# Conv-branch layer norm, SiLU and spill of the hybrid layer: from one pass per column block to stages over all three blocks

A Trainium2 kernel in Tile, reviewed for correctness before it was run.

## The reference

~~~python
import jax, jax.numpy as jnp
from jax import lax
import numpy as np
D_MODEL = 1024
BATCH = 1
SEQ = 1024
DEPTH = 1
DEC_BATCH = 1
DEC_SEQ = 32
PAST_LEN = 512
CHUNK = 64
C_CONV = D_MODEL // 2
CONV_WIDTH = 31
N_HEADS = 8
HEAD_DIM = 64
D_ATTN = N_HEADS * HEAD_DIM
D_FF = 4 * D_MODEL
Q_BLOCK = 128
LN_EPS = 1e-5
ATTN_SCALE = HEAD_DIM ** -0.5
NEG_INF = -1e30
DN_ALPHA = (2 * DEPTH) ** 0.25
DN_BETA = (8 * DEPTH) ** -0.25
OFF_GLU = 0
OFF_Q = OFF_GLU + 2 * C_CONV
OFF_K = OFF_Q + D_ATTN
OFF_V = OFF_K + D_ATTN
OFF_F = OFF_V + D_ATTN
OFF_G = OFF_F + N_HEADS
D_IN = OFF_G + 2 * D_MODEL
kernel_name = "conformer_conv_fox_gated_hybrid_step"
def _layer_norm(x, g, b):
    xf = x.astype(jnp.float32)
    mu = jnp.mean(xf, axis=-1, keepdims=True)
    var = jnp.mean(jnp.square(xf - mu), axis=-1, keepdims=True)
    y = (xf - mu) * lax.rsqrt(var + LN_EPS) * g.astype(jnp.float32) + b.astype(jnp.float32)
    return y.astype(x.dtype)
def _in_proj(x, w_in, b_f):
    bsz, t, _ = x.shape
    p = jnp.einsum('btd,de->bte', x, w_in)
    u = p[..., OFF_GLU:OFF_GLU + C_CONV] * jax.nn.sigmoid(p[..., OFF_GLU + C_CONV:OFF_Q])
    q = p[..., OFF_Q:OFF_K].reshape(bsz, t, N_HEADS, HEAD_DIM)
    k = p[..., OFF_K:OFF_V].reshape(bsz, t, N_HEADS, HEAD_DIM)
    v = p[..., OFF_V:OFF_F].reshape(bsz, t, N_HEADS, HEAD_DIM)
    logf = jax.nn.log_sigmoid(p[..., OFF_F:OFF_G].astype(jnp.float32) + b_f.astype(jnp.float32))
    g_conv = jax.nn.sigmoid(p[..., OFF_G:OFF_G + D_MODEL])
    g_attn = jax.nn.sigmoid(p[..., OFF_G + D_MODEL:D_IN])
    return u, q, k, v, logf, g_conv, g_attn
def _conv_branch(u_ext, w_dw, b_dw, ln_g, ln_b, w_out):
    y = lax.conv_general_dilated(
        u_ext, w_dw[:, None, :].astype(u_ext.dtype), window_strides=(1,), padding='VALID',
        dimension_numbers=('NWC', 'WIO', 'NWC'), feature_group_count=C_CONV)
    y = jax.nn.silu(_layer_norm(y + b_dw, ln_g, ln_b))
    return jnp.einsum('btc,cd->btd', y, w_out)
def _fox_attend(q, k, v, cq, ck, q_pos, k_pos):
    s = jnp.einsum('bqhd,bkhd->bhqk', q, k).astype(jnp.float32) * ATTN_SCALE
    bias = jnp.swapaxes(cq, 1, 2)[:, :, :, None] - jnp.swapaxes(ck, 1, 2)[:, :, None, :]
    mask = k_pos[None, :] <= q_pos[:, None]
    s = jnp.where(mask, s + bias, NEG_INF)
    p = jax.nn.softmax(s, axis=-1)
    return jnp.einsum('bhqk,bkhd->bqhd', p.astype(v.dtype), v)
def _fox_prompt(q, k, v, logf):
    bsz, t = q.shape[:2]
    c = jnp.cumsum(logf, axis=1)
    k_pos = jnp.arange(t)
    def block(i):
        start = i * Q_BLOCK
        qb = lax.dynamic_slice_in_dim(q, start, Q_BLOCK, axis=1)
        cb = lax.dynamic_slice_in_dim(c, start, Q_BLOCK, axis=1)
        return _fox_attend(qb, k, v, cb, c, start + jnp.arange(Q_BLOCK), k_pos)
    o = lax.map(block, jnp.arange(t // Q_BLOCK))
    return jnp.moveaxis(o, 0, 1).reshape(bsz, t, D_ATTN)
def _fox_sample(q, k, v, logf, cache_k, cache_v, cache_logf):
    bsz, t = q.shape[:2]
    past = cache_k.shape[1]
    k_all = jnp.concatenate([cache_k, k], axis=1)
    v_all = jnp.concatenate([cache_v, v], axis=1)
    c = jnp.cumsum(jnp.concatenate([cache_logf.astype(jnp.float32), logf], axis=1), axis=1)
    o = _fox_attend(q, k_all, v_all, c[:, past:], c, past + jnp.arange(t), jnp.arange(past + t))
    return o.reshape(bsz, t, D_ATTN)
def _tail(x, y_conv, o_attn, g_conv, g_attn, w_attn_out, w_o, ln1_g, ln1_b, w_up, w_down, ln2_g, ln2_b):
    y_attn = jnp.einsum('bte,ed->btd', o_attn, w_attn_out)
    mix = jnp.einsum('btd,de->bte', g_conv * y_conv + g_attn * y_attn, w_o)
    x1 = _layer_norm(DN_ALPHA * x + mix, ln1_g, ln1_b)
    h = jnp.square(jax.nn.relu(jnp.einsum('btd,df->btf', x1, w_up)))
    return _layer_norm(DN_ALPHA * x1 + jnp.einsum('btf,fd->btd', h, w_down), ln2_g, ln2_b)
def setup_inputs(seed: int = 0) -> dict:
    key = jax.random.key(seed)
    ks = jax.random.split(key, 24)
    f32 = jnp.float32
    def nrm(k, shape, scale):
        return jax.random.normal(k, shape, f32) * scale
    return {
        "x_prompt": nrm(ks[0], (BATCH, SEQ, D_MODEL), 1.0),
        "x_sample": nrm(ks[1], (DEC_BATCH, DEC_SEQ, D_MODEL), 1.0),
        "cache_conv": nrm(ks[2], (DEPTH, DEC_BATCH, CONV_WIDTH - 1, C_CONV), 0.5),
        "cache_k": nrm(ks[3], (DEPTH, DEC_BATCH, PAST_LEN, N_HEADS, HEAD_DIM), 1.0),
        "cache_v": nrm(ks[4], (DEPTH, DEC_BATCH, PAST_LEN, N_HEADS, HEAD_DIM), 1.0),
        "cache_logf": jax.nn.log_sigmoid(3.0 + nrm(ks[5], (DEPTH, DEC_BATCH, PAST_LEN, N_HEADS), 1.0)),
        "w_in": nrm(ks[6], (DEPTH, D_MODEL, D_IN), D_MODEL ** -0.5),
        "b_f": 3.0 + nrm(ks[7], (DEPTH, N_HEADS), 0.5),
        "w_dw": nrm(ks[8], (DEPTH, CONV_WIDTH, C_CONV), CONV_WIDTH ** -0.5),
        "b_dw": nrm(ks[9], (DEPTH, C_CONV), 0.02),
        "ln_conv_g": 1.0 + nrm(ks[10], (DEPTH, C_CONV), 0.02),
        "ln_conv_b": nrm(ks[11], (DEPTH, C_CONV), 0.02),
        "w_conv_out": nrm(ks[12], (DEPTH, C_CONV, D_MODEL), C_CONV ** -0.5),
        "w_attn_out": nrm(ks[13], (DEPTH, D_ATTN, D_MODEL), D_ATTN ** -0.5),
        "w_o": nrm(ks[14], (DEPTH, D_MODEL, D_MODEL), DN_BETA * D_MODEL ** -0.5),
        "ln1_g": 1.0 + nrm(ks[15], (DEPTH, D_MODEL), 0.02),
        "ln1_b": nrm(ks[16], (DEPTH, D_MODEL), 0.02),
        "w_up": nrm(ks[17], (DEPTH, D_MODEL, D_FF), D_MODEL ** -0.5),
        "w_down": nrm(ks[18], (DEPTH, D_FF, D_MODEL), DN_BETA * D_FF ** -0.5),
        "ln2_g": 1.0 + nrm(ks[19], (DEPTH, D_MODEL), 0.02),
        "ln2_b": nrm(ks[20], (DEPTH, D_MODEL), 0.02),
    }
def reference(x_prompt, x_sample, cache_conv, cache_k, cache_v, cache_logf,
              w_in, b_f, w_dw, b_dw, ln_conv_g, ln_conv_b, w_conv_out, w_attn_out, w_o,
              ln1_g, ln1_b, w_up, w_down, ln2_g, ln2_b):
    xp, xs = x_prompt, x_sample
    conv_p, k_p, v_p, lf_p = [], [], [], []
    conv_s, k_s, v_s, lf_s = [], [], [], []
    hist = CONV_WIDTH - 1
    for l in range(DEPTH):
        u, q, k, v, logf, gc, ga = _in_proj(xp, w_in[l], b_f[l])
        u_ext = jnp.pad(u, ((0, 0), (hist, 0), (0, 0)))
        y_conv = _conv_branch(u_ext, w_dw[l], b_dw[l], ln_conv_g[l], ln_conv_b[l], w_conv_out[l])
        o_attn = _fox_prompt(q, k, v, logf)
        xp = _tail(xp, y_conv, o_attn, gc, ga, w_attn_out[l], w_o[l],
                   ln1_g[l], ln1_b[l], w_up[l], w_down[l], ln2_g[l], ln2_b[l])
        conv_p.append(u_ext[:, -hist:])
        k_p.append(k)
        v_p.append(v)
        lf_p.append(logf)
        u, q, k, v, logf, gc, ga = _in_proj(xs, w_in[l], b_f[l])
        u_ext = jnp.concatenate([cache_conv[l].astype(u.dtype), u], axis=1)
        y_conv = _conv_branch(u_ext, w_dw[l], b_dw[l], ln_conv_g[l], ln_conv_b[l], w_conv_out[l])
        o_attn = _fox_sample(q, k, v, logf, cache_k[l], cache_v[l], cache_logf[l])
        xs = _tail(xs, y_conv, o_attn, gc, ga, w_attn_out[l], w_o[l],
                   ln1_g[l], ln1_b[l], w_up[l], w_down[l], ln2_g[l], ln2_b[l])
        conv_s.append(u_ext[:, -hist:])
        k_s.append(k)
        v_s.append(v)
        lf_s.append(logf)
    return (xp, xs,
            jnp.stack(conv_p), jnp.stack(k_p), jnp.stack(v_p), jnp.stack(lf_p),
            jnp.stack(conv_s), jnp.stack(k_s), jnp.stack(v_s), jnp.stack(lf_s))
_drawn_inputs = setup_inputs
def setup_inputs(seed=0):
    import zlib
    import numpy as np
    out = dict(_drawn_inputs(seed))
    spreads = {}
    factors = {'cache_logf': 54.624,
     'b_dw': 8.0,
     'ln_conv_g': 23.718,
     'ln_conv_b': 24.564,
     'ln1_g': 2.745,
     'ln1_b': 2.741,
     'ln2_g': 8.194,
     'ln2_b': 8.374,
     'cache_k': 3.655}
    for name, (base, spread) in spreads.items():
        noise = np.random.default_rng([zlib.crc32(name.encode()), seed]).standard_normal(out[name].shape)
        drawn = base * np.exp(spread * noise) if base else spread * noise
        out[name] = __import__('jax').numpy.asarray(drawn.astype(out[name].dtype))
    for name, factor in factors.items():
        out[name] = (out[name] * factor).astype(out[name].dtype)
    return out
~~~

## The kernel before

This version passed the check below.

Parts that the change does not touch are left out, as marked.

~~~python
from itertools import chain
from contextlib import ExitStack, contextmanager
import numpy as np
import concourse.bass as bass
from concourse import mybir
from concourse._compat import with_exitstack
F32 = mybir.dt.float32
F32R = mybir.dt.float32r
BF16 = mybir.dt.bfloat16
AF = mybir.ActivationFunctionType
ALU = mybir.AluOpType
AX = mybir.AxisListType
PSUM = bass.MemoryType.PSUM
P = 128
D = 1024
SEQ = 1024
DEC = 32
T = SEQ + DEC
NCH = 3
CH = T // NCH
PAST = 512
NKS = PAST + DEC
C_CONV = 512
WID = 31
HIST = WID - 1
H = 8
DH = 64
D_FF = 4096
EPS = 1e-5
ALPHA = 2.0 ** 0.25
BIG = 1e30
KD = D // P
NJ = C_CONV // P
UE = HIST + SEQ + HIST + DEC
NC = SEQ + HIST + DEC
CC = NC // 3
NT = SEQ // P
FB = 4
NFB = D_FF // P // FB
RW = 1040
VW = 260
RB = 4
RAWB = 4
GA = 6
Q0 = 16
HB = 5
BIAS = 0
LAG = 1000
YM = 2
XB = 4
SLACK = 0
WARM = 19
MARGIN = 3000.0
GB = 2
ROWS = range(NT)
MUS = "n2"
SBIAS = 0
VBIAS = 1000
RBIAS = 1000
KM = 3
PSUB = (0, 2)
SPOOL = (4, 5)
RSUB = (3, 4, 5, 6, 7)
RDVE = ((0, 1), (2,))
TAIL = (352, 352, 352)
UPS = {0: ((0, CH), (CH, 2 * CH)), 2: ((2 * CH, T),)}
PRM = {}
NPRM = 0
# ... lines 69 to 72 left out
class Issue:
# ... lines 74 to 108 left out
    def service(self):
        self.always()
        groups = set()
        for s in list(self.background):
            if s[2] in groups:
                continue
            while s[1] is not None and self.due(s[1]) <= self.t["pe"]:
                s[1] = next(s[0], None)
            if s[1] is None:
                self.background.remove(s)
            else:
# ... lines 120 to 124 left out
    def finish(self, last):
        for s in list(self.background):
            if last in self.background and s[2] == last[2]:
                while s[1] is not None:
                    s[1] = next(s[0], None)
                self.background.remove(s)
# ... lines 131 to 134 left out
    def drain(self):
        while self.background:
            s = min(self.background, key=lambda s: max(self.due(s[1]), self.t["dve"] + SLACK))
            s[1] = next(s[0], None)
            if s[1] is None:
                self.background.remove(s)
    def pick(self, n, bias=0.0):
        pool, dve = (max(self.t[e], self.t["pe"] - 500) for e in ("pool", "dve"))
        return "pool" if pool + n * 1.97 + 150 + bias < dve + n * 1.01 + 80 else "dve"
    def step(self, force=False):
        while self.filler:
            f = self.filler[0]
            if f[1] is not None and not force and self.due(f[1]) > self.t["pe"]:
                return False
            more = next(f[0], False)
            if more is False:
                self.filler.pop(0)
            else:
                f[1] = more
                self.service()
                return True
        return False
    def fill(self, *need):
# ... lines 158 to 168 left out
    def dma(self, out, in_):
        self.run("dma", max(450, Issue.size(out) * out.shape[0] * 4 / 360), [out], [in_])
        out, in_ = (t.bitcast(F32) if t.dtype == F32R else t for t in (out, in_))
        self.nc.sync.dma_start(out, in_)
    def mm(self, ps, w, x, start, stop):
        n = self.size(ps)
        self.run("pe", max(107, n / 2.36) if x.dtype != F32 else max(430, n * 1.71), [ps], [w, x])
        self.nc.tensor.matmul(ps, lhsT=w, rhs=x, start=start, stop=stop)
    def tr(self, ps, x, ident):
        self.run("pe", 107, [ps], [x])
        self.nc.tensor.transpose(ps, x, ident)
    def act(self, out, in_, func, bias=None, **kw):
        aps = [] if bias is None else [bias]
        self.run("act", self.size(in_) * 0.81 + (62 if self.psum(in_) else 103) + 93 * len(aps),
                 [out] + [v for k, v in kw.items() if k == "accum_out"], [in_] + aps)
        if bias is not None:
            kw["bias"] = bias
        self.nc.scalar.activation(out, in_, func, **kw)
    def cp(self, out, in_):
        self.run("dve", self.size(in_) * (1.01 if self.psum(in_) else 0.51) + 80, [out], [in_])
        self.nc.vector.tensor_copy(out, in_)
    def tt(self, out, a, b, op, eng="dve"):
        n = self.size(out)
        self.run(eng, n * 1.01 + 80 if eng == "dve" else n * 1.97 + 150, [out], [a, b])
        (self.nc.vector if eng == "dve" else self.nc.gpsimd).tensor_tensor(out, a, b, op)
    def ts(self, out, a, s1, s2, *ops):
        self.run("dve", self.size(out) * (1.01 if self.psum(a) else 0.51) + 130, [out], [a])
        self.nc.vector.tensor_scalar(out, a, s1, s2, *ops)
    def stt(self, out, a, s, b, op0, op1):
        self.run("dve", self.size(out) * 1.01 + 140, [out], [a, b])
        self.nc.vector.scalar_tensor_tensor(out, a, s, b, op0, op1)
    def recip(self, out, in_):
        self.run("dve", self.size(out) * 6.05 + 80, [out], [in_])
        self.nc.vector.reciprocal(out, in_)
class Slots:
    def __init__(self, issue, pool):
        self.issue, self.pool, self.used = issue, pool, {}
    def tile(self, shape, dtype, name, tag=None, bufs=1):
        if tag is None:
            return self.pool.tile(shape, dtype, name=name)
        t = self.pool.tile(shape, dtype, name=name, tag=tag, bufs=bufs)
# ... lines 210 to 219 left out
def hybrid_layer(ctx: ExitStack, tc, io):
    nc = tc.nc
    I = Issue(nc)
    dma, mm, act, cp, tt, ts, stt = I.dma, I.mm, I.act, I.cp, I.tt, I.ts, I.stt
    ADD, SUB, MUL, MAX, MIN = ALU.add, ALU.subtract, ALU.mult, ALU.max, ALU.min
    @contextmanager
    def pool(name, **kw):
        with tc.tile_pool(name=name, bufs=1, reuse_waits="tile", **kw) as p:
            yield Slots(I, p)
    ctx.enter_context(tc.manual_schedule(engines={mybir.EngineType.PE, mybir.EngineType.DVE, mybir.EngineType.Activation, mybir.EngineType.Pool}))
    const = ctx.enter_context(pool("const"))
    ring = ctx.enter_context(pool("ring"))
    chunks = [slice(c * CH, (c + 1) * CH) for c in range(NCH)]
    qk_s = {n: tc.dram_tile([H * DH, T], F32, name=f"{n}_s") for n in ("qh", "ql", "kh", "kl")}
    v_s = tc.dram_tile([H, P, NT, P], F32, name="v_s")
    vn_s = tc.dram_tile([H, DEC, P], F32, name="vn_s")
    c_s = tc.dram_tile([4, P, P], F32, name="c_s")
    g_s = tc.dram_tile([16, P, T], F32, name="g_s")
    s_s = [tc.dram_tile([NJ, P, T], F32, name=f"s{i}_s") for i in range(2)]
    up_s = [[tc.dram_tile([P, D], F32, name=f"up{i}{j}_s") for j in range(2)] for i in range(FB)]
    o_s = [tc.dram_tile([H * DH, T], F32, name=f"o{i}_s") for i in range(2)]
    ident = const.tile([P, P], F32, name="ident")
    prm = const.tile([P, NPRM], F32, name="prm")
    eps = const.tile([P, 1], F32, name="eps")
    nc.gpsimd.memset(eps, EPS)
    tiny = const.tile([P, 1], F32, name="tiny")
    act(tiny, eps, AF.Sigmoid)
    def par(name, j):
        return prm[:, PRM[name] + j:PRM[name] + j + 1]
    plan = [io["w_in"][m] for j in range(NJ) for m in (NJ + j, j)]
    plan += [io["w_v"][half, g] for half in range(2) for g in range(2)]
    plan += [io["w_in"][m + j] for j in range(4) for m in (8, 12)]
# ... lines 252 to 257 left out
    class Weights:
        def __init__(self):
            self.raw, self.parts, self.taken, self.done, self.halves = [], [], 0, 0, 0
            self.engine = "dve"
        def load(self):
            i = len(self.raw)
            self.raw.append(ring.tile([P, RW // 2], F32, tag="raw", bufs=RAWB, name=f"raw{i}"))
# ... lines 265 to 267 left out
        def split(self):
            i = self.halves
            self.halves += 1
            if i % 2 == 0:
                self.parts.append([ring.tile([P, RW], F32R, tag=x, bufs=RB, name=f"{x}{i // 2}") for x in ("whi", "wlo")])
            n = plan[i // 2].shape[1] // 2
            hi, lo = (t[:, i % 2 * n:(i % 2 + 1) * n] for t in self.parts[-1])
            raw = self.raw[i][:, :n]
            act(hi, raw, AF.Copy)
            tt(lo, raw, f32(hi), SUB, self.engine)
        def ahead(self):
            while len(self.raw) < min(2 * len(plan), self.halves + RAWB):
                self.load()
            while self.halves < min(len(self.raw), 2 * (self.done + RB)) and \
                    I.ready(self.raw[self.halves]) <= I.t["pe"]:
                self.split()
# ... lines 284 to 293 left out
            return self.parts[i]
        def drop(self):
            self.done += 1
    W = Weights()
    I.always = W.ahead
    def mm3(ps, terms, late=False, low=False):
        order = [(0, i, j) for i in range(len(terms)) for j in range(3)]
        if late:
            order.sort(key=lambda o: o[2] == 2)
        if low:
            order.sort(key=lambda o: o[2] == 1)
        n = len(order)
        for s, (_, i, j) in enumerate(order):
            wh, wl, xh, xl = terms[i]
            mm(ps, wl if j == 2 else wh, xl if j == 1 else xh, s == 0, s == n - 1)
            if s % (8 if low else 6) == (7 if low else 5) and s < n - 1:
                yield False
        yield True
    def dense(ps, terms, late=False):
        for _ in mm3(ps, terms, late):
            I.service()
    def total(pl, src, tag, n, engs):
        part = {}
        for s, e in zip(src, engs):
            if e not in part:
                part[e] = [s, None]
            elif part[e][1] is None:
                a = pl.tile([P, n], F32, tag=f"lns_{e}", bufs=1, name=f"lns_{e}_{tag}")
                tt(a, part[e][0], s, ADD, e)
                part[e][1] = a
            else:
                tt(part[e][1], part[e][1], s, ADD, e)
        a = part["dve"][1]
        if "pool" in part:
            tt(a, a, part["pool"][1], ADD)
        return a
    def norm_rows(pl, psl, tiles, mean, tag, n, s, engs, done):
        yield (MARGIN, [s])
        mu = psl(f"mu_{tag}")[:, :n]
        mm(mu, mean, s, True, True)
        sq = []
        for i, t in enumerate(tiles):
            tt(t, t, mu, SUB)
            q = pl.tile([P, n], F32, tag="lnsq", bufs=len(tiles), name=f"sq{i}_{tag}")
            act(q, t, AF.Square)
            sq.append(q)
        s = total(pl, sq, f"v{tag}", n, engs)
        yield (MARGIN, [s])
        var = psl(f"var_{tag}")[:, :n]
        mm(var, mean, s, True, True)
        rstd = pl.tile([P, n], F32, tag="lnrstd", bufs=1, name=f"rstd_{tag}")
        act(rstd, var, AF.Sqrt, bias=eps)
        I.recip(rstd, rstd)
        yield from done(rstd)
    xp = ctx.enter_context(pool("x"))
    def row(i, name, dtype=F32R):
        return xp.tile([P, T], dtype, tag=f"x{i}", bufs=1, name=name)
    xh = [row(k, f"xh{k}") for k in range(KD)]
    xl = [row(KD + k, f"xl{k}") for k in range(KD)]
    def on_x(w, c, rows=None):
        return [(col(w[0], k), col(w[1], k), xh[k][:, chunks[c]], xl[k][:, chunks[c]]) for k in range(KD)]
    def gates(tiles, banks, staging, tag, bufs, xh_read=None):
        for m in tiles:
            w = W.take()
            split = xh_read is not None and m == tiles[-1]
            parts = {}
            for c in range(NCH):
                if c not in parts:
                    two = range(c, NCH) if split and c == NCH - 2 else (c,)
                    for b in two:
                        ps = banks(f"g{m}_{b}")[:, :CH]
                        parts[b] = ps, mm3(ps, on_x(w, b), low=len(two) > 1)
                    if len(two) > 1:
                        for b in two:
                            for _ in range(2):
                                next(parts[b][1])
                                yield None
                        xh_read()
                ps, steps = parts[c]
                for last in steps:
                    if not last:
                        yield None
                g = staging.tile([P, CH], F32, tag=tag, bufs=bufs, name=f"gt{m}_{c}")
                act(g, ps, AF.Copy)
                dma(g_s[m, :, chunks[c]], g)
                if c == NCH - 1:
                    W.drop()
                yield None
    with pool("conv") as pv_, pool("a") as pa, pool("pa", space=PSUM) as psa:
        num = [0]
        def bank(name):
            num[0] += 1
            return psa.tile([P, 512], F32, tag="acc", bufs=8, name=f"ps_{name}_{num[0]}")
        def x_stream():
            raw = []
            def issue():
                i = len(raw)
                if i < 4 * NCH:
                    r = pa.tile([P, 2, CH], F32, tag="xr", bufs=XB, name=f"xr{i}")
# ... lines 393 to 403 left out
            for i in range(4 * NCH):
                if i == 1:
                    W.split()
                    W.load()
                    W.load()
                yield [raw[i]]
                cs = chunks[i // 4]
                for n in range(2):
                    k = 2 * (i % 4) + n
                    act(xh[k][:, cs], raw[i][:, n, :], AF.Copy)
                    tt(xl[k][:, cs], raw[i][:, n, :], f32(xh[k][:, cs]), SUB)
                xin.append(i)
                for _ in range((0, 1, 1, 2)[i] if i < 4 else 1):
                    issue()
        warm = pa.tile([P, 256], BF16, name="warm")
        nc.vector.memset(warm, 1.0)
        ps = bank("warm")[:, :256]
        for _ in range(WARM):
            nc.tensor.matmul(ps, lhsT=warm[:, :P], rhs=warm, start=True, stop=True)
        xin = []
        xs = I.add(x_stream(), "x")
        def need_x(pieces):
            while len(xin) < pieces:
                xs[1] = next(xs[0], None)
        need_x(4)
        ones = pa.tile([P, P], F32, name="ones")
        nc.gpsimd.memset(ones, 1.0)
        mean_c = pv_.tile([P, P], F32, name="mean_c")
        nc.gpsimd.memset(mean_c, 1.0 / C_CONV)
        mean_d = const.tile([P, P], F32, name="mean_d")
        nc.gpsimd.memset(mean_d, 1.0 / D)
        zt = pa.tile([P, 9, H], F32, name="zt")
        nc.gpsimd.memset(zt, 0.0)
        cum = pa.tile([P, 16, H], F32, name="cum")
        nc.gpsimd.memset(cum, 0.0)
        u = [pv_.tile([P, UE], F32, name=f"u{j}") for j in range(NJ)]
        ca = [pv_.tile([P, NC], F32, name=f"ca{j}") for j in range(NJ)]
        lfs = pa.tile([P, 5, H], F32, name="lfs")
        cst = pa.tile([P, 2 * P + DEC], F32, name="cst")
        tri = cst[:, 0:P]
        bfs = const.tile([P, 2 * P + DEC], BF16, name="bfs")
        ident_b, mask_b, mask_s = bfs[:, 0:P], bfs[:, P:2 * P], bfs[:, 2 * P:]
        def small_loads():
            dma(prm, io["prm"])
            for j in range(NJ):
                nc.gpsimd.memset(u[j][:, 0:HIST], 0.0)
                dma(u[j][:, HIST + SEQ:HIST + SEQ + HIST], io["cache_conv"][:, j, :])
            dma(ident, io["cst"][:, 0:P])
            dma(cst, io["cst"][:, P:])
            dma(lfs[:, 0:4, :], io["cache_logf"])
        sig, glu_w = {}, {}
        def glu(kind, j, c):
            ps = bank(f"glu{kind}{j}")[:, :CH]
            if (kind, j) not in glu_w:
                glu_w[kind, j] = W.take()
            dense(ps, on_x(glu_w[kind, j], c), late=(kind, j, c) == ("b", 0, 0))
            if kind == "b":
                sig[j, c] = pa.tile([P, CH], F32, tag="sig", bufs=4, name=f"sig{j}_{c}")
                act(sig[j, c], ps, AF.Sigmoid)
            elif c < 2:
                tt(u[j][:, HIST + c * CH:HIST + (c + 1) * CH], ps, sig[j, c], MUL)
            else:
                e = SEQ - 2 * CH
                tt(u[j][:, HIST + 2 * CH:HIST + SEQ], ps[:, :e], sig[j, c][:, :e], MUL)
                tt(u[j][:, UE - DEC:UE], ps[:, e:], sig[j, c][:, e:], MUL)
                dma(io["conv_p"][:, j, :], u[j][:, SEQ:SEQ + HIST])
                dma(io["conv_d"][:, j, :], u[j][:, UE - HIST:UE])
        def conv():
            for j in range(NJ):
                w = [par("w_dw", j * WID + t) for t in range(WID)]
                yield [u[j]]
                ts(ca[j], u[j][:, 0:NC], w[0], par("b_dw", j), MUL, ADD)
                for t in range(1, WID):
                    yield ("dve", 1500)
                    stt(ca[j], u[j][:, t:t + NC], w[t], ca[j], MUL, ADD)
            for c in range(3):
                cs = slice(c * CC, (c + 1) * CC)
                tiles = [ca[j][:, cs] for j in range(NJ)]
                s = total(pv_, tiles, f"m{c}", CC, ("dve",) * 4)
                def done(rstd, c=c, cs=cs, tiles=tiles):
                    for j, y in enumerate(tiles):
                        yield ("dve", 1500)
                        stt(y, y, par("lcg", j), rstd, MUL, MUL)
                        sg = pv_.tile([P, CC], F32, tag="csig", bufs=2, name=f"csig{c}_{j}")
                        act(sg, y, AF.Sigmoid, bias=par("lcb", j))
                        stt(y, y, par("lcb", j), sg, ADD, MUL)
                        if j == 0:
                            hi, lo = (pv_.tile([P, NJ, CC], F32R, tag=x, bufs=1, name=f"{x}{c}") for x in ("csh", "csl"))
                        act(hi[:, j, :], y, AF.Copy)
                        tt(lo[:, j, :], y, f32(hi[:, j, :]), SUB)
                    for dst, src in ((s_s[0], hi), (s_s[1], lo)):
                        dst = dst.rearrange("j p t -> p j t")
                        if c < 2:
                            dma(dst[:, :, cs], src)
                        else:
                            e = SEQ - 2 * CC
                            dma(dst[:, :, 2 * CC:SEQ], src[:, :, :e])
                            dma(dst[:, :, SEQ:T], src[:, :, CC - DEC:])
                yield from norm_rows(pv_, bank, tiles, mean_c, f"c{c}", CC, s,
                                     ("dve",) * 4, done)
        logf = pa.tile([P, 9, H], F32, name="logf")
        def forget():
            yield [zt, cst, ident]
            cp(bfs[:, 0:P], ident)
            cp(bfs[:, P:2 * P + DEC], cst[:, P:2 * P + DEC])
            z, e, den, s, s2, q, mz = (pa.tile([P, 9, H], F32, name=n) for n in ("z", "e", "den", "s", "s2", "q", "mz"))
            bf = prm[:, PRM["bf"]:PRM["bf"] + H]
            tt(z, zt, bf.unsqueeze(1).to_broadcast([P, 9, H]), ADD)
            stt(e, z, -1.0, z, MUL, MAX)
            act(e, e, AF.Exp, scale=-1.0)
            yield [e]
            ts(den, e, 2.0, None, ADD)
            I.recip(den, den)
            tt(s, e, den, MUL)
            tt(s2, s, s, MUL)
            ts(q, s2, 1.0 / 17, None, MUL)
            for n in (15, 13, 11, 9, 7, 5, 3):
                stt(q, q, 1.0 / n, s2, ADD, MUL)
            stt(q, q, 1.0, s, ADD, MUL)
            ts(mz, z, 0.0, None, MIN)
            stt(logf, q, -2.0, mz, MUL, ADD)
            dma(io["logf"], logf)
            cp(lfs[:, 4, :], logf[:, 8, :])
            yield (MARGIN, [logf, lfs])
            for src, nt, at in ((logf, 8, 0), (lfs, 5, 8)):
                ps = bank("cum")[:, :128]
                r = src[:, 0:nt, :].rearrange("p t h -> p (t h)")
                mm(ps[:, 0:nt * H], tri, r, True, True)
                mm(ps[:, 64:64 + nt * H], ones, r, True, True)
                pre = pa.tile([P, 9, H], F32, name=f"pre{at}")
                nc.vector.memset(pre[:, 0, :], 0.0)
                for t in range(nt - 1):
                    tt(pre[:, t + 1, :], ps[:, 64 + t * H:64 + (t + 1) * H], pre[:, t, :], ADD)
                tt(cum[:, at:at + nt, :], ps[:, 0:nt * H].rearrange("p (t h) -> p t h", h=H), pre[:, 0:nt, :], ADD)
            yield (MARGIN, [cum])
            ps = bank("cumt")[:, :P]
            I.tr(ps, cum.rearrange("p t h -> p (t h)"), ident)
            crow = pa.tile([P, 4, P], F32R, name="crow")
            act(crow[:, 0, :], ps, AF.Copy)
            tt(crow[:, 1, :], ps, f32(crow[:, 0, :]), SUB)
            act(crow[:, 2:4, :], f32(crow[:, 0:2, :]), AF.Copy, scale=-1.0)
            dma(c_s.rearrange("s r i -> r s i"), crow)
        for c in range(NCH):
# ... lines 547 to 549 left out
            for j in range(2):
                for kind in "ba":
                    glu(kind, j, c)
                    if c == NCH - 1:
                        W.drop()
                if c == NCH - 1 and j == 0:
                    I.add(conv(), "conv")
        for j in range(2, NJ):
            for kind in "ba":
                for c in range(NCH):
                    glu(kind, j, c)
                W.drop()
        for half in range(2):
            ws = [W.take() for g in range(2)]
            for t in range(9):
                tk = slice(t * P, (t + 1) * P) if t < 8 else slice(T - P, T)
                ps = bank("v")[:, :VW]
                terms = []
                for k in range(KD):
                    wh, wl = (w[:, (k % 4) * VW:(k % 4 + 1) * VW] for w in ws[k // 4])
                    terms.append((xh[k][:, tk], xl[k][:, tk], wh, wl))
                dense(ps, terms)
                r = P if t < 8 else DEC
                ps = ps[P - r:P, :]
                v32 = pa.tile([P, 256], F32, tag="v32", bufs=2, name=f"v32_{half}_{t}")
                act(v32[:r], ps[:, 0:256], AF.Copy)
                act(zt[0:r, t, 4 * half:4 * half + 4], ps[:, 256:VW], AF.Copy)
                vs = pa.tile([P, 4, P], F32R, tag="vs", bufs=2, name=f"vs_{half}_{t}")
                vv = v32[:r].rearrange("p (h d) -> p h d", h=4)
                cp(vs[:r, :, 0:DH], vv)
                tt(vs[:r, :, DH:P], vv, f32(vs[:r, :, 0:DH]), SUB)
                hs = slice(4 * half, 4 * half + 4)
                if t < 8:
                    dma(io["v"][t * P:(t + 1) * P, half * 256:(half + 1) * 256], v32)
                    dma(v_s[hs, :, t, :].rearrange("h p e -> p h e"), vs)
                else:
                    dma(io["v"][SEQ:T, half * 256:(half + 1) * 256], v32[:r])
                    dma(vn_s[hs, :, :].rearrange("h p e -> p h e"), vs[:r])
            W.drop()
            W.drop()
        I.add(forget(), "forget")
        for m in range(4):
            for name in "qk":
                w = W.take()
                for c in range(NCH):
                    ps = bank(name)[:, :CH]
                    dense(ps, on_x(w, c))
                    a = pa.tile([P, CH], F32, tag="qk32", bufs=2, name=f"{name}32_{m}_{c}")
                    act(a, ps, AF.Copy, scale=-0.125 if name == "q" else 1.0)
                    hi = pa.tile([P, CH], F32R, tag="qkh", bufs=2, name=f"{name}h_{m}_{c}")
                    cp(hi, a)
                    lo = pa.tile([P, CH], F32R, tag="qkl", bufs=2, name=f"{name}l_{m}_{c}")
                    tt(lo, a, f32(hi), SUB)
                    rows = slice(m * P, (m + 1) * P)
                    if name == "k":
                        dma(io["k"][rows, chunks[c]], a)
                    dma(qk_s[name + "h"][rows, chunks[c]], hi)
                    dma(qk_s[name + "l"][rows, chunks[c]], lo)
                W.drop()
        for _ in gates(range(GA), bank, pa, "sig", 4):
            I.service()
        I.flush()
    yr = {t: [] for t in ("sh", "sl", "oh", "ol")}
    yw, yc, folded = [], [], []
    def load_o(k, new=None):
        for i, t in enumerate(("oh", "ol")):
            yr[t].append(new(f"y{t}{k}") if new else row(8 + 3 * i + k, f"y{t}{k}"))
            dma(yr[t][k], o_s[i][k * P:(k + 1) * P, :])
    def y_terms(b, m, c):
        w = yw[m]
        return [(col(w[0], 4 * b + k), col(w[1], 4 * b + k), h[:, chunks[c]], l[:, chunks[c]])
                for k, (h, l) in enumerate(zip(yr["so"[b] + "h"], yr["so"[b] + "l"]))]
    W.engine = "pool"
    with pool("b") as pb, pool("pb", space=PSUM) as psb:
        k2s, q2s = [], []
        for i in range(2):
            k2 = pb.tile([P, 2 * NKS], F32R, name=f"k2_{i}")
            nc.vector.memset(f32(k2[DH:P, :]), 1.0)
            q2 = pb.tile([P, SEQ], F32R, name=f"q2_{i}")
            nc.gpsimd.memset(f32(q2[DH:P, :]), 0.0)
            dma(q2[DH:DH + 2, :], k2[DH:DH + 2, 0:SEQ])
            k2s.append(k2)
            q2s.append(q2)
        sq = [pb.tile([P, 2 * (P + DEC)], F32R, name=f"sq{i}") for i in range(2)]
        sqv = [t.rearrange("p (n x) -> p n x", n=2)[:, :, 0:DEC] for t in sq]
        sq1, sq2 = ([t[:, 0:P], t[:, P:2 * P]] for t in sq)
        for t in sq:
            nc.gpsimd.memset(f32(t), 0.0)
        dma(sqv[1][DH:DH + 2], k2s[0][DH:DH + 2, 0:2 * DEC].rearrange("p (n x) -> p n x", n=2))
        crows = [c_s[2 * i:2 * i + 2].rearrange("s (t h) i -> h s t i", h=H) for i in range(2)]
        new = slice(SEQ, T)
        def bbank(name):
            return psb.tile([P, 512], F32, tag="acc", bufs=2, name="ps_" + name)
        def load_s():
            for i, t in enumerate(("sh", "sl")):
                for k in range(4):
                    yr[t].append(row(4 * i + k, f"y{t}{k}"))
            for cs in chunks:
                for k in range(4):
                    for i, t in enumerate(("sh", "sl")):
                        dma(yr[t][k][:, cs], s_s[i][k, :, cs])
        def early():
            for k in range(min(3, len(folded) // 2)):
                load_o(k)
            for m in range(YM):
                yw.append(W.take())
                yc.append(row(14 + m, f"yc{m}", F32))
                for c in range(NCH):
                    terms = y_terms(0, m, c)
                    yield [t for t4 in terms for t in t4]
                    ps = bbank(f"yc{m}_{c}")[:, :CH]
                    for last in mm3(ps, terms):
                        if not last:
                            yield None
                    act(yc[m][:, chunks[c]], ps, AF.Copy)
                    yield None
        I.filler.append([gates(range(GA, 16), bbank, pb, "g", GB, load_s), None])
        I.filler.append([early(), None])
        def load_head(h, i):
            hr = slice(h * DH, (h + 1) * DH)
            k1 = pb.tile([P, 2 * NKS], F32R, tag="k1", bufs=2, name=f"k1_{h}")
            q1 = pb.tile([P, SEQ], F32R, tag="q1", bufs=2, name=f"q1_{h}")
            k2, q2 = k2s[i % 2], q2s[h % 2]
            v = pb.tile([P, 10, P], F32R, tag="v", bufs=2, name=f"v_{h}")
            dma(k1[0:DH, 0:SEQ], qk_s["kh"][hr, 0:SEQ])
            dma(k1[DH:P, 0:SEQ], qk_s["kh"][hr, 0:SEQ])
            dma(q1[0:DH], qk_s["qh"][hr, 0:SEQ])
            dma(q1[DH:P], qk_s["ql"][hr, 0:SEQ])
            dma(k2[0:DH, 0:SEQ], qk_s["kl"][hr, 0:SEQ])
            dma(k2[DH:DH + 2, 0:SEQ].rearrange("s (t i) -> s t i", i=P), crows[0][h, :, 0:NT, :])
            dma(q2[0:DH], qk_s["qh"][hr, 0:SEQ])
            dma(q2[DH + 2:DH + 4, :].rearrange("s (t i) -> s t i", i=P), crows[1][h, :, 0:NT, :])
            dma(v[:, 0:NT, :], v_s[h])
            return k1, k2, q1, q2, v
        def load_cached(g, i):
            k1 = pb.tile([P, 2 * NKS], F32R, tag="k1", bufs=2, name=f"sk1_{g}")
            k2 = k2s[i % 2]
            v = pb.tile([P, 10, P], F32R, tag="v", bufs=2, name=f"sv_{g}")
            hs, hr = slice(2 * g, 2 * g + 2), slice(2 * g * DH, 2 * (g + 1) * DH)
            def heads(t):
                return t.rearrange("p (n x) -> p n x", n=2)
# ... lines 691 to 704 left out
            raw = pb.tile([P, 2, PAST], F32, tag="ckr", bufs=1, name=f"ckr{g}")
            dma(raw, io["cache_k"][hs].rearrange("h p t -> p h t"))
            rv = pb.tile([P, 2, 4, DH], F32, tag="cvr", bufs=1, name=f"cvr{g}")
# ... lines 708 to 730 left out
        def softmax_a(ps, n, tag):
            mn = pb.tile([P, 1], F32, tag="mn", bufs=4, name=f"mn_{tag}")
            I.run("dve", n * 1.01 + 80, [mn], [ps])
            nc.vector.tensor_reduce(mn, ps, axis=AX.X, op=MIN)
            p = pb.tile([P, SEQ], F32, tag="p", bufs=3, name=f"p_{tag}")[:, :n]
            rs = pb.tile([P, 1], F32, tag="rs", bufs=4, name=f"rs_{tag}")
# ... lines 737 to 741 left out
        def fold(pv, n, tag, outs, parts=1):
            a, b = (pb.tile([DH, 256], F32, tag=x, bufs=1, name=f"{x}_{tag}")[:, :parts * n] for x in ("oa", "ob"))
# ... lines 744 to 749 left out
            oh = pb.tile([DH, 256], F32R, tag="oh", bufs=2, name=f"oh_{tag}")[:, :n]
            I.run("pool", n * 3.0 + 120, [oh], [a])
            nc.gpsimd.tensor_copy(oh, a)
            ol = pb.tile([DH, 256], F32R, tag="ol", bufs=2, name=f"ol_{tag}")[:, :n]
# ... lines 754 to 757 left out
        class Rows:
            def __init__(self, ops, h, r, pair):
                self.ops, self.h, self.r, self.pair, self.n = ops, h, r, pair, (r + 1) * P
            def scores(self):
                k1, k2, q1, q2, _ = self.ops
                n, tag = self.n, f"{self.h}_{self.r}"
                ps = psb.tile([P, SEQ], F32, tag="s", bufs=2, name=f"ps_s_{tag}")
# ... lines 765 to 777 left out
            def turn(self):
                b = self.r % 2
                self.rest = []
                for g in range(0, self.r + 1, 4):
                    if len(self.pair) <= g // 4:
                        nm = f"{self.h}_{self.r}_{g}"
                        self.pair.append([pb.tile([P, 4, 256], F32R, tag=x, bufs=3, name=x + nm) for x in ("th", "tl")])
                    m = min(g + 4, self.r + 1) - g
                    pt = psb.tile([P, 4, P], F32, tag="tr", bufs=2, name=f"ps_tr_{self.h}_{self.r}_{g}")
# ... lines 787 to 792 left out
            def values(self):
# ... lines 794 to 798 left out
                pv = psb.tile([P, 512], F32, tag="tr", bufs=2, name=f"ps_pv{h}_{j}")
# ... lines 800 to 807 left out
        class Stream:
            def __init__(self, ops, g):
                self.ops, self.g = ops, g
            def scores(self):
                k1, k2, q1, q2, _ = self.ops
                I.flush("cached")
                ps = psb.tile([P, SEQ], F32, tag="s", bufs=2, name=f"ps_ss{self.g}")
# ... lines 815 to 826 left out
            def turn(self):
                g, p = self.g, self.p
                t = pb.tile([P, 4, 256], F32R, tag="th", bufs=3, name=f"sth{g}").rearrange("p k (s x) -> p s k x", s=2)
                self.t = [t[:, 0, kt, :] for kt in range(4)] + [t[:, 1, 0, :]]
                self.rest = []
                for dst, k0, k1 in ((t[:, 0], 0, 4), (t[:, 1, 0:1], 4, 5)):
                    pt = psb.tile([P, 4, P], F32, tag="tr", bufs=2, name=f"ps_str{g}_{k0}")
# ... lines 834 to 841 left out
            def values(self):
                g, v = self.g, self.ops[4]
                I.fill(v, *self.t)
                pv = psb.tile([P, 512], F32, tag="tr", bufs=2, name=f"ps_spv{g}")
# ... lines 846 to 895 left out
    def cbank(name, tag="acc", bufs=5):
        num[0] += 1
        return psc.tile([P, 512], F32, tag=tag, bufs=bufs, name=f"ps_{name}_{num[0]}")
    def big(name):
        return (pc.tile([P, KD, CH], F32R, tag="xmh", bufs=3, name=name + "h"),
                pc.tile([P, KD, CH], F32R, tag="xml", bufs=3, name=name + "l"))
    with pool("y") as py:
        for k in range(len(yr["oh"]), 4):
            load_o(k, (lambda n: py.tile([P, T], F32R, name=n)) if k == 3 else None)
# ... lines 905 to 910 left out
        def load_g(m, c):
            for b in range(2):
                g = py.tile([P, CH], F32, tag=f"g{b}", bufs=6, name=f"yg{b}_{m}_{c}")
# ... lines 914 to 944 left out
    LNW = max(CH, *TAIL)
    acc = [row(m, f"acc{m}", F32) for m in range(KD)]
    def run_sum(cs, m, s, tag, eng="dve"):
# ... lines 948 to 950 left out
        if m == 1:
            s = pc2.tile([P, LNW], F32, tag="lnsum", bufs=2, name=f"lnsum_{tag}")[:, :cs.stop - cs.start]
# ... lines 953 to 957 left out
    def squares(sq, t, total, nth, n, tag):
        m = len(sq)
        q = pc2.tile([P, LNW], F32, tag=f"lnsq{nth % 2}", bufs=3, name=f"lnsq{m}_{tag}")[:, :n]
        act(q, t, AF.Square)
        sq.append(q)
        if m == 2:
            total = pc2.tile([P, LNW], F32, tag="lnvar", bufs=2, name=f"lnvar_{tag}")[:, :n]
# ... lines 965 to 967 left out
        return total
    def mean(ps, parts):
        for i, a in enumerate(parts):
            mm(ps, mean_d, a, i == 0, i == len(parts) - 1)
# ... lines 972 to 974 left out
    def norm_steps(cs, tag, s, emit, need, nth):
# ... lines 976 to 983 left out
        if tag >= MUS:
            mus = pc2.tile([P, LNW], F32, tag="xr", bufs=3, name=f"lnmu_{tag}")[:, :n]
# ... lines 986 to 995 left out
        rstd = pc2.tile([P, LNW], F32, tag="lnrstd", bufs=2, name=f"rstd_{tag}")[:, :n]
# ... lines 997 to 1003 left out
    def load_x(i):
        if i < NCH * KD:
            xrs.append(pc2.tile([P, LNW], F32, tag="xr", bufs=3, name=f"xr2_{i}")[:, :CH])
# ... lines 1007 to 1010 left out
    for c in range(NCH):
# ... lines 1012 to 1022 left out
        xt.append(xc)
        def emit(m, rstd, tiles, xc=xc):
            stt(tiles[m], tiles[m], par("l1g", m), rstd, MUL, MUL)
            for m in range(max(m - 1, 0), m if m < KD - 1 else KD):
# ... lines 1027 to 1031 left out
    with pool("h") as ph:
        hidden = []
        def up(i, cs):
# ... lines 1035 to 1039 left out
            r = ph.tile([P, CH], F32, tag="r", bufs=2, name=f"r{fb}_{i}_{cs.start}")[:, :n]
# ... lines 1041 to 1064 left out
        for fb in range(NFB):
# ... lines 1066 to 1071 left out
            for i, c in order:
                f = fb * FB + i
                if len(ws) == i:
# ... lines 1075 to 1078 left out
                    hs.append([row(8 + 2 * (f % HB) + n, f"{x}{f}") if f % HB < 4 else
                               ph.tile([P, T], F32R, tag=x, bufs=HB - 4, name=f"{x}{f}") for n, x in enumerate(("hh", "hl"))])
# ... lines 1081 to 1098 left out
        def output(cs, new=False):
            n = cs.stop - cs.start
            if new:
                out = [f32(pc.tile([P, KD, CH], F32R, tag=x, bufs=3, name=f"out{x}"))[:, :4, :n] for x in ("xmh", "xml")]
            def emit(m, rstd, tiles):
                t = tiles[m]
                o = out[m // 4][:, m % 4, :] if new else t
# ... lines 1106 to 1118 left out
        for i, cs in enumerate(tail):
# ... lines 1120 to 1135 left out
            if i == 0:
                for j in range(FB):
                    k = pc.tile([P, KD, CH], F32R, tag=("xmh", "xml")[j % 2], bufs=3, name=f"keep{j}").rearrange("p k t -> p (k t)")
# ... lines 1139 to 1145 left out
        def spare(name):
            return pc2.tile([P, LNW], F32, tag="xr", bufs=3, name=name)[:, :n]
# ... lines 1148 to 1188 left out
        rstd = pc2.tile([P, LNW], F32, tag="lnrstd", bufs=2, name="rstd_last")[:, :n]
# ... lines 1190 to 1196 left out
_OUTS = [("y", (KD, P, T)), ("conv_p", (P, NJ, HIST)), ("conv_d", (P, NJ, HIST)), ("k", (H * DH, T)),
# ... lines 1198 to 1232 left out
def kernel(**inputs):
# ... lines 1234 to 1238 left out
    for name, a in _laid_out(inputs).items():
        arrays[f"in_{name}_dram"] = a
        io[name] = nc.dram_tensor(f"in_{name}_dram", a.shape, F32, kind="ExternalInput").ap()
    for name, shape in _OUTS:
        io[name] = nc.dram_tensor(f"out_{name}_dram", shape, F32, kind="ExternalOutput").ap()
# ... lines 1244 to 1260 left out
~~~

## The change

The layer norm after the depthwise convolution ran block by block, so DVE, PE and ScalarE waited on one another through each block's chain of sum, mean, variance and reciprocal. The new code runs each stage over all three 362-column blocks before the next: sums, then means and squares, then variances and square roots, then reciprocals. The scale, sigmoid, SiLU and high/low split become twelve pieces in a software pipeline, where one piece's sigmoid overlaps the finish of the piece before it. Each finished piece goes to the DRAM spill by itself instead of four at a time.

~~~diff
--- before.py
+++ after.py
@@ -311,41 +311,8 @@
         yield True
     def dense(ps, terms, late=False):
         for _ in mm3(ps, terms, late):
             I.service()
-    def total(pl, src, tag, n, engs):
-        part = {}
-        for s, e in zip(src, engs):
-            if e not in part:
-                part[e] = [s, None]
-            elif part[e][1] is None:
-                a = pl.tile([P, n], F32, tag=f"lns_{e}", bufs=1, name=f"lns_{e}_{tag}")
-                tt(a, part[e][0], s, ADD, e)
-                part[e][1] = a
-            else:
-                tt(part[e][1], part[e][1], s, ADD, e)
-        a = part["dve"][1]
-        if "pool" in part:
-            tt(a, a, part["pool"][1], ADD)
-        return a
-    def norm_rows(pl, psl, tiles, mean, tag, n, s, engs, done):
-        yield (MARGIN, [s])
-        mu = psl(f"mu_{tag}")[:, :n]
-        mm(mu, mean, s, True, True)
-        sq = []
-        for i, t in enumerate(tiles):
-            tt(t, t, mu, SUB)
-            q = pl.tile([P, n], F32, tag="lnsq", bufs=len(tiles), name=f"sq{i}_{tag}")
-            act(q, t, AF.Square)
-            sq.append(q)
-        s = total(pl, sq, f"v{tag}", n, engs)
-        yield (MARGIN, [s])
-        var = psl(f"var_{tag}")[:, :n]
-        mm(var, mean, s, True, True)
-        rstd = pl.tile([P, n], F32, tag="lnrstd", bufs=1, name=f"rstd_{tag}")
-        act(rstd, var, AF.Sqrt, bias=eps)
-        I.recip(rstd, rstd)
-        yield from done(rstd)
     xp = ctx.enter_context(pool("x"))
     def row(i, name, dtype=F32R):
         return xp.tile([P, T], dtype, tag=f"x{i}", bufs=1, name=name)
     xh = [row(k, f"xh{k}") for k in range(KD)]
@@ -475,33 +442,63 @@
                 ts(ca[j], u[j][:, 0:NC], w[0], par("b_dw", j), MUL, ADD)
                 for t in range(1, WID):
                     yield ("dve", 1500)
                     stt(ca[j], u[j][:, t:t + NC], w[t], ca[j], MUL, ADD)
+            blocks = [slice(c * CC, (c + 1) * CC) for c in range(3)]
+            tiles = [[ca[j][:, cs] for j in range(NJ)] for cs in blocks]
+            def summed(kind, c, src):
+                a = pv_.tile([P, CC], F32, tag="lns", bufs=3, name=f"lns_{kind}{c}")
+                tt(a, src[0], src[1], ADD)
+                for t in src[2:]:
+                    tt(a, a, t, ADD)
+                return a
+            sums, rstds = [], []
             for c in range(3):
-                cs = slice(c * CC, (c + 1) * CC)
-                tiles = [ca[j][:, cs] for j in range(NJ)]
-                s = total(pv_, tiles, f"m{c}", CC, ("dve",) * 4)
-                def done(rstd, c=c, cs=cs, tiles=tiles):
-                    for j, y in enumerate(tiles):
-                        yield ("dve", 1500)
-                        stt(y, y, par("lcg", j), rstd, MUL, MUL)
-                        sg = pv_.tile([P, CC], F32, tag="csig", bufs=2, name=f"csig{c}_{j}")
-                        act(sg, y, AF.Sigmoid, bias=par("lcb", j))
-                        stt(y, y, par("lcb", j), sg, ADD, MUL)
-                        if j == 0:
-                            hi, lo = (pv_.tile([P, NJ, CC], F32R, tag=x, bufs=1, name=f"{x}{c}") for x in ("csh", "csl"))
-                        act(hi[:, j, :], y, AF.Copy)
-                        tt(lo[:, j, :], y, f32(hi[:, j, :]), SUB)
-                    for dst, src in ((s_s[0], hi), (s_s[1], lo)):
-                        dst = dst.rearrange("j p t -> p j t")
+                sums.append(summed("m", c, tiles[c]))
+                yield ("dve", 1500)
+            for c in range(3):
+                yield (MARGIN, [sums[c]])
+                mu = bank(f"mu_c{c}")[:, :CC]
+                mm(mu, mean_c, sums[c], True, True)
+                sq = []
+                for i, t in enumerate(tiles[c]):
+                    tt(t, t, mu, SUB)
+                    sq.append(pv_.tile([P, CC], F32, tag="lnsq", bufs=4, name=f"sq{i}_c{c}"))
+                    act(sq[-1], t, AF.Square)
+                sums[c] = summed("v", c, sq)
+            for c in range(3):
+                yield (MARGIN, [sums[c]])
+                var = bank(f"var_c{c}")[:, :CC]
+                mm(var, mean_c, sums[c], True, True)
+                rstds.append(pv_.tile([P, CC], F32, tag="lnrstd", bufs=3, name=f"rstd_c{c}"))
+                act(rstds[-1], var, AF.Sqrt, bias=eps)
+            for r in rstds:
+                yield ("dve", 1500)
+                I.recip(r, r)
+            pieces = [(c, j) for c in range(3) for j in range(NJ)]
+            late = None
+            for piece in pieces + [None]:
+                yield ("dve", 1500)
+                if piece:
+                    c, j = piece
+                    y = tiles[c][j]
+                    stt(y, y, par("lcg", j), rstds[c], MUL, MUL)
+                    sg = pv_.tile([P, CC], F32, tag="csig", bufs=2, name=f"csig{c}_{j}")
+                    act(sg, y, AF.Sigmoid, bias=par("lcb", j))
+                if late:
+                    c, j, y, s = late
+                    stt(y, y, par("lcb", j), s, ADD, MUL)
+                    hi, lo = (pv_.tile([P, CC], F32R, tag=x, bufs=4, name=f"{x}{c}_{j}") for x in ("csh", "csl"))
+                    act(hi, y, AF.Copy)
+                    tt(lo, y, f32(hi), SUB)
+                    for dst, src in ((s_s[0][j], hi), (s_s[1][j], lo)):
                         if c < 2:
-                            dma(dst[:, :, cs], src)
+                            dma(dst[:, blocks[c]], src)
                         else:
                             e = SEQ - 2 * CC
-                            dma(dst[:, :, 2 * CC:SEQ], src[:, :, :e])
-                            dma(dst[:, :, SEQ:T], src[:, :, CC - DEC:])
-                yield from norm_rows(pv_, bank, tiles, mean_c, f"c{c}", CC, s,
-                                     ("dve",) * 4, done)
+                            dma(dst[:, 2 * CC:SEQ], src[:, :e])
+                            dma(dst[:, SEQ:T], src[:, CC - DEC:])
+                late = (*piece, y, sg) if piece else None
         logf = pa.tile([P, 9, H], F32, name="logf")
         def forget():
             yield [zt, cst, ident]
             cp(bfs[:, 0:P], ident)
~~~

## The check

The check is the build for the chip, then a run in the instruction-level simulator with its race detector on. The run must end, and the outputs must be finite and agree with the reference within bounds. The ways it can end:

A. it passes
B. a data race: two accesses to the same memory (SBUF, PSUM or DRAM) that nothing orders, a PSUM bank conflict among them
C. a semaphore race: a wait that different increments can meet, or an increment or clear that is not ordered with a wait and can change what the wait sees
D. deadlock or hang: instructions wait on each other for ever, whether the build finds the cycle, the simulator stops, or the run times out
E. NaN or inf turns up in an output or on the way
F. wrong values: finite, but they differ from the reference by more than the check allows
G. a read of memory that was never written or still holds another tile's data, or an access out of bounds
H. the build refuses the kernel: no space, an operand or instruction that the hardware rules do not allow, or a check of the builder such as low-precision accumulation
I. the chip stops the program with an error

## The review, before the run

**SBUF space (first risk).** The `conv` and `a` pools are open together, on top of `const`, `ring` and `x`. Bytes per partition, with `CC` = 1086/3 = 362, so 1448 per block tile:
- `const` is about 2.3 K.
- `ring` is 4·2080 + 8·4160 = 41,600.
- `x` is 16·4224 = 67,584.
- `a` is 39,552: `xr` 11,264, `sig` 5,632, the three `qk` tags 8,448, `vs` and `v32` 6,144, and the rest small.
- `conv` before is 58,912: `u` 17,856, `ca` 17,376, `lnsq` 5,792, `csig` 2,896, `csh`/`csl` 11,584, `lns_dve` and `lnrstd` 1,448 each, `mean_c` 512.

The total before is about 209,960.

The change keeps `csh`/`csl` level, since four `[P, CC]` slots equal one `[P, NJ, CC]`. It raises the sums to `tag="lns", bufs=3` and the reciprocals to `tag="lnrstd", bufs=3`. That adds four tiles, or 5,792 bytes, for a total of about 215,750.

The Trainium skill's "SBUF — State Buffer" page leaves about 208 KiB of each partition, 212,992 bytes, after the descriptor scratch. The old version fitted with about 3,000 to spare; the new one is about 2,760 over.

The other phases support that ceiling. The `b` phase sums to about 210,090 and the `h` phase to about 211,460. Both sit just under it, and the code reuses `xr` and `xmh` slots to stay there. The lines that construct `nc` are not shown, so a smaller scratch cannot be excluded.

**The pipelined tail (wrong if it builds).** Each trip sets `y = tiles[c][j]` for the current piece. Then `c, j, y, s = late` rebinds `y` to the previous piece, and `late = (*piece, y, sg)` stores that rebound `y`.
- Trip 0 has no `late`, so it stores `(0, 0, y00, sg00)`.
- Trip 1 finishes `y00` and stores `(0, 1, y00, sg01)`.
- Trip 2 applies `lcb` of j=1 and `sg01` to `y00` again and writes the result to `s_s[..][1]`.

The tile therefore stays `y00` for all twelve finishes, and eleven of twelve spilled pieces are wrong. Values stay finite because each pass adds a bias and multiplies by a sigmoid. With `ln_conv_g` scaled by about 24, the error in the layer outputs is far beyond any bound. Only the tile is mixed up: `c`, `j` and `sg` survive because `*piece` and `s` are separate names.

**Slots and order, checked safe.**
- `lns`: m0..m2 fill three slots. v0 takes m0's slot after `mm(mu, mean_c, sums[c], ...)` has read it, and likewise for v1 and v2.
- `lnsq`, bufs=4: the next block's squares come after `summed("v", c, sq)` has read the old ones.
- `lnrstd`: three tiles in three slots, no reuse.
- `csig`, bufs=2: the tile of piece p+1 takes the slot of p-1, whose last read was issued in trip p. No cycle.
- `csh`/`csl`, bufs=4: reuse waits for the spill DMAs of four pieces earlier, which depend on nothing later.
- PSUM: each `mu` and `var` bank is written and fully read between two yields, from an eight-slot tag. `first_mm` is set through `start=True`, one group per bank.
- Cross-engine order comes from Tile's tracking; no hand-written semaphores are involved.

**Shapes and indices.** `s_s[0][j]` is `[P, T]`. The last block gives `e` = 1024-724 = 300 prompt columns, and `CC - DEC` = 330 starts the 32 decode columns. Both match the old layout. `f32(hi)` and the bitcast in `dma` are used elsewhere on the same tile kind.

**Uninitialised reads.** Every `sums`, `sq`, `rstds` and `sg` tile is written before it is read.

**Numerics of the staged part.** Mean, centring, variance, `eps`, square root and reciprocal are the same operations as before.

Least trusted: the two `bufs=3` tags against the SBUF limit, which the build meets first. The rebound `y` comes next and would decide the result if the space sufficed.

A 1%, B 1%, C 0%, D 1%, E 1%, F 37%, G 1%, H 58%, I 0%.

Forecast: H.

## The result

The version gave wrong values.

~~~text
output 0 (1, 1024, 1024): relative error 1.110e+00 (under 2e-2 is asked for); farthest at (0, 943, 171): 23.903242111206055 for -22.348413467407227
output 1 (1, 32, 1024): relative error 1.208e+00 (under 2e-2 is asked for); farthest at (0, 13, 900): -22.221399307250977 for 20.680389404296875
output 2 (1, 1, 30, 512): relative error 4.173e-07 (under 2e-2 is asked for); farthest at (0, 0, 29, 474): 2.2207272052764893 for 2.2207298278808594
output 3 (1, 1, 1024, 8, 64): relative error 3.241e-07 (under 2e-2 is asked for); farthest at (0, 0, 612, 4, 9): 1.5232830047607422 for 1.5232855081558228
output 4 (1, 1, 1024, 8, 64): relative error 3.237e-07 (under 2e-2 is asked for); farthest at (0, 0, 672, 1, 55): -0.37837961316108704 for -0.3783818483352661
output 5 (1, 1, 1024, 8): relative error 2.472e-06 (under 2e-2 is asked for); farthest at (0, 0, 886, 1): -0.5752427577972412 for -0.5752468109130859
output 6 (1, 1, 30, 512): relative error 5.262e-07 (under 2e-2 is asked for); farthest at (0, 0, 21, 183): 1.689314365386963 for 1.6893178224563599
output 7 (1, 1, 32, 8, 64): relative error 4.329e-07 (under 2e-2 is asked for); farthest at (0, 0, 3, 1, 0): -2.011888027191162 for -2.0118908882141113
output 8 (1, 1, 32, 8, 64): relative error 4.300e-07 (under 2e-2 is asked for); farthest at (0, 0, 1, 2, 31): 2.026122570037842 for 2.0261197090148926
output 9 (1, 1, 32, 8): relative error 2.547e-06 (under 2e-2 is asked for); farthest at (0, 0, 8, 7): -0.31431257724761963 for -0.31431517004966736
~~~

## The repair

A later version passed the same check. Against the failing version:

~~~diff
--- before.py
+++ after.py
@@ -479,23 +479,23 @@
             for piece in pieces + [None]:
                 yield ("dve", 1500)
                 if piece:
                     c, j = piece
                     y = tiles[c][j]
                     stt(y, y, par("lcg", j), rstds[c], MUL, MUL)
                     sg = pv_.tile([P, CC], F32, tag="csig", bufs=2, name=f"csig{c}_{j}")
                     act(sg, y, AF.Sigmoid, bias=par("lcb", j))
                 if late:
-                    c, j, y, s = late
-                    stt(y, y, par("lcb", j), s, ADD, MUL)
+                    c, j, z, s = late
+                    stt(z, z, par("lcb", j), s, ADD, MUL)
                     hi, lo = (pv_.tile([P, CC], F32R, tag=x, bufs=4, name=f"{x}{c}_{j}") for x in ("csh", "csl"))
-                    act(hi, y, AF.Copy)
-                    tt(lo, y, f32(hi), SUB)
+                    act(hi, z, AF.Copy)
+                    tt(lo, z, f32(hi), SUB)
                     for dst, src in ((s_s[0][j], hi), (s_s[1][j], lo)):
                         if c < 2:
                             dma(dst[:, blocks[c]], src)
                         else:
                             e = SEQ - 2 * CC
                             dma(dst[:, 2 * CC:SEQ], src[:, :e])
                             dma(dst[:, SEQ:T], src[:, CC - DEC:])
                 late = (*piece, y, sg) if piece else None
         logf = pa.tile([P, 9, H], F32, name="logf")
~~~

## Why

**The fault.** In the piece loop the name `y` does two jobs. The first half of a trip sets it to the current tile with `y = tiles[c][j]`, scales that tile, and takes its sigmoid into `sg`. The second half then runs `c, j, y, s = late`, which rebinds `y` to the tile of the earlier piece. The trip ends with `late = (*piece, y, sg) if piece else None`, which should save the current tile but saves the rebound one.

**Counting the trips.** `pieces + [None]` gives 13 trips.
- Trip 0 has no `late`, so `y` is still the tile of (0, 0), here y00. It stores (0, 0, y00, sg00).
- Trip 1 scales the tile of (0, 1) and makes sg01. It rebinds `y` to y00 and finishes y00 correctly into `s_s[0][0]` and `s_s[1][0]`. It then stores (0, 1, y00, sg01).
- Trip 2 finishes y00 again, with the `lcb` of j=1 and sg01, and spills it as channel group 1. It stores (0, 2, y00, sg02).
- The pattern holds until trip 12, where `piece` is `None`. That trip spills y00 after its twelfth pass as piece (2, 3).

All twelve finishes therefore act on y00, and eleven of the twelve spilled pieces are wrong. The other eleven tiles are scaled but never get their bias, sigmoid product or spill. The indices `c`, `j` and the sigmoid stay right: they come from `*piece` and `sg`, and neither of these names is rebound in the second half. Values stay finite because each extra pass only adds a bias and multiplies by a sigmoid.

**How this gives the message.** The spill feeds `load_s`, then the convolution half of the mix, then both layer norms, so it reaches only outputs 0 and 1. Those show relative errors of 1.110 and 1.208. The k, v, logf and convolution-history outputs do not depend on the spill, and they agree to about 3e-7 to 3e-6.

Prompt token 943 lies in block 2 at column 943 − 724 = 219, so its spilled values come from y00, a tile of block 0. Decode row 13 reads column 330 + 13 = 343 of the same tile. Only prompt tokens 0 to 361 of channel group 0 were spilled correctly.

**The repair.** The decisive line is `c, j, z, s = late`. With the older tile under its own name, `y` still means the current piece when `late` is rebuilt. The `stt`, `act` and `tt` lines that now use `z` must follow the rename, since otherwise they would finish the current tile. The repair changes no other line. It cures the fault: each piece is now finished once, on its own tile, with its own bias and sigmoid.

Everything else in the restructuring stays as it was in the repaired version, which passed. That covers the stages over all three blocks, the `bufs=3` tags, the per-piece spills and the slot rotation, so none of them caused the failure.

**Not settled.** The sizes 1.110 and 1.208 and the sign flips at the farthest points are not derived here. The real SBUF limit is not known either. The runs show only that both versions fit in it.

## On a chip

It would do the same harm on a chip: the emitted instructions themselves finish and spill the wrong tile, so the layer outputs would be wrong with no error raised. This rests on the code alone; no chip run is shown.

## The review in hindsight

The review found the cause. Its paragraph on the pipelined tail follows `y` through trips 0, 1 and 2, counts eleven wrong pieces of twelve, and predicts finite values with errors "far beyond any bound". The runs bear this out. It still chose H, at 58% against 37% for F.

The step that went wrong is "The other phases support that ceiling". The sums for the `b` and `h` phases come from a version that built. They show that at least that much space exists, and say nothing about how far above it the limit lies. The ceiling of 212,992 bytes was taken from a skill page's approximate figure, and the review itself noted that the lines constructing `nc` were not shown.

The failing version built and ran, and the repaired one passed, both with the same `lns` and `lnrstd` tags at `bufs=3`. So either the limit is higher or the count is off. A margin of 2,760 bytes, about 1.3%, against an inferred limit deserved less weight than a rebinding that could be traced to the end in plain Python.

## What to carry to other kernels

When a loop is turned into a software pipeline, follow each name through one whole trip in which both halves run, and check that what is stored for the next trip is still the current item and not the one just unpacked. Looking only at what the first two trips write out is not enough: the first finish here is right, and the first wrong one comes in the third trip, though the stored tuple is already wrong at the end of the second. Space used by a version that builds is only a lower bound on the limit, so a small overshoot against an inferred limit is weaker evidence than a fault that can be traced in the code.
